# A change to a kernel

A Trainium2 kernel in raw Bass. Each change is traced through the code before it is run; then its result is given, and at the end why.

## The inputs

From the reference program:

~~~python
D_MODEL = 1024
BATCH = 1
SEQ = 256
DEPTH = 2
HEAD_DIM = 64
BRANCH_WIDTH = 512
N_BRANCH = 4
SSM_HEADS = 8
SSM_HEAD_DIM = 64
SSM_INNER = SSM_HEADS * SSM_HEAD_DIM
SSM_GROUPS = 2
SSM_STATE = 128
SSM_CONV = 4
SSM_CHUNK = 256
SSM_CONV_CH = SSM_INNER + 2 * SSM_GROUPS * SSM_STATE
FOX_HEADS = 8
MOBA_HEADS = 8
MOBA_BLOCK = 256
MOBA_TOPK = 3
MOBA_Q_BLOCK = 64
DSA_HEADS = 8
IDX_HEADS = 4
IDX_DIM = 64
DSA_TOPK = 256
Q_BLOCK = 128
ROPE_THETA = 10000.0
FFN_HIDDEN = -(-8 * D_MODEL // (3 * 256)) * 256
EPS = 1e-6
IN_SPLITS = (
    SSM_INNER, SSM_INNER, SSM_GROUPS * SSM_STATE, SSM_GROUPS * SSM_STATE, SSM_HEADS,
    FOX_HEADS * HEAD_DIM, FOX_HEADS * HEAD_DIM, FOX_HEADS * HEAD_DIM, FOX_HEADS,
    MOBA_HEADS * HEAD_DIM, MOBA_HEADS * HEAD_DIM, MOBA_HEADS * HEAD_DIM,
    DSA_HEADS * HEAD_DIM, DSA_HEADS * HEAD_DIM, DSA_HEADS * HEAD_DIM,
    IDX_HEADS * IDX_DIM, IDX_DIM, IDX_HEADS,
)
D_IN = sum(IN_SPLITS)
CTX_LEN = 256
GRID_W = 64
A_HEADS = 4
def setup_inputs(seed=0):
    out = dict(first_inputs(seed))
    for name, value in second_inputs(seed + 1).items():
        if name != "x":
            out[name + "_2"] = value
    return out
def setup_inputs(seed=0):
    import zlib
    import numpy as np
    out = dict(_drawn_inputs(seed))
    spreads = {}
    factors = {'b_gate': 4.639,
     'norm1_g_2': 3.804,
     'ln_v_g_2': 6.679,
     'ln_v_b_2': 8.0,
     'b_s_2': 8.0,
     'q_norm_g_2': 8.0,
     'k_norm_g_2': 8.0,
     'lam_q1_2': 3.173,
     'lam_k1_2': 197.168,
     'lam_q2_2': 6.094,
     'lam_k2_2': 189.168,
     'subln_g_2': 5.692,
     'conv_b_2': 8.0,
     'ln_c_g_2': 8.0,
     'ln_c_b_2': 37.693,
     'ffn_conv_b_2': 8.0,
     'norm2_g_2': 3.944}
    for name, (base, spread) in spreads.items():
        noise = np.random.default_rng([zlib.crc32(name.encode()), seed]).standard_normal(out[name].shape)
        drawn = base * np.exp(spread * noise) if base else spread * noise
        out[name] = jnp.asarray(drawn.astype(out[name].dtype))
    for name, factor in factors.items():
        out[name] = (out[name] * factor).astype(out[name].dtype)
    return out
~~~

## The kernel

This version passes the check below. Parts that the changes do not touch are left out, as marked.

~~~python
import math
from contextlib import ExitStack
import numpy as np
import concourse.bass as bass
from concourse import mybir
ALU = mybir.AluOpType
ACT = mybir.ActivationFunctionType
F32 = mybir.dt.float32
F32R = mybir.dt.float32r
AX_X = mybir.AxisListType.X
P = 128
D = 1024
KD = D // P
SEQ = 256
DEPTH = 2
EPS = 1e-6
NEG = -1e30
NW = 512
# ... lines 19 to 21 left out
C_Z, C_XBC, C_DT = 0, 512, 1536
# ... lines 23 to 34 left out
B_HEADS, B_V, B_QK = 4, 128, 64
C_Q, C_K, C_V, C_C = 512, 1024, 1536, 2048
IN_COLS = 2560
C_CONV = 31
PADC = C_CONV // 2
MODS = 6
RING_W, RING_S, AHEAD = 4, 4, 3
OPERAND_AT, OPERAND_STEP = 384, 512
SLAB_K = 2
# ... lines 44 to 46 left out
class Step:
    def __init__(self, kind, n=None, gain=None, x=None, sums0=None, out0=None, used=None, src=None, col=None,
                 waits=None, dst=None, kt=None, bank=None, hi=None, blocks=None, s=None, weight=None, layer=None, row=None,
                 w=None, act=None, tiles=None, banks=None, first=None, last=None, c=None, a=None, evac=None, turned=None,
# ... lines 51 to 57 stand in the diff
        self.w, self.act, self.tiles, self.banks, self.first, self.last, self.c, self.a, self.evac = w, act, tiles, banks, first, last, c, a, evac
        self.turned, self.ready, self.l, self.bank_t, self.xs, self.h, self.q, self.sums, self.ybanks = turned, ready, l, bank_t, xs, h, q, sums, ybanks
# ... lines 60 to 65 stand in the diff
        self.steps = []
        self.uses = [0] * 8
# ... lines 68 to 70 left out
        self.free = FREE_BANKS
        self.slabs = []
# ... lines 73 to 80 left out
    def misc(self):
        return self.bank(self.free[self.tick("free_turn") % len(self.free)])
# ... lines 83 to 90 left out
    def tick(self, name, n=1):
        self.count[name] = self.count.get(name, 0) + n
        return self.count[name]
    def now(self, name):
        return self.count.get(name, 0)
    def add(self, kind, **k):
        st = Step(kind=kind, **k)
        self.steps.append(st)
        return st
def warm(pl, n):
    return Step(kind="warm", n=n, waits=[("psum_free7", pl.uses[7])])
def drained(*banks):
    return [(f"psum_free{b}", k + 1) for b, k in banks]
# ... lines 104 to 111 left out
def weave(slabs, others):
    out, i = [], 0
    for at, st in others:
        while i < min(at, len(slabs)):
            out.append(slabs[i])
            i += 1
        out.append(st)
    return out + slabs[i:]
def riding(slabs, att, splits):
# ... lines 121 to 130 stand in the diff
            banks.append(pl.gemm_bank())
        for at, k in enumerate(order):
            n = min(SLAB_K, nk - k)
            last = at == len(order) - 1
            st = Step(kind="slab", s=len(pl.slabs), weight=weight, layer=layer, row=row0 + k, n=n, col=col0 + a, w=w,
                      act=act, kt=kt0 + k, tiles=tiles, banks=banks, first=at == 0, last=last, c=c, a=a, evac=evac,
                      turned=turned, **more)
            st.ready = []
            if c == 0 and hasdict:
# ... lines 140 to 151 stand in the diff
                    st.after = mod_ride(pl, pl.mod_bank)
                elif pl.mod_since % pl.mod_every == pl.mod_gap:
                    st.after = mod_reader(pl, pl.mod_bank)
            elif (pl.mod_queue or pl.mod_last) and tiles == 2 and st.s >= 3 * RING_W:
                if pl.mod_queue and at % 4 == 0 and at + 3 < len(order):
                    st.after = mod_ride(pl, pl.next_bank())
                elif at % 4 == 2:
                    st.after = mod_reader(pl, pl.next_bank())
    return steps
# ... lines 161 to 165 left out
    st = Step(kind="slab", s=len(pl.slabs), weight="w_mod_2", layer=l, c=c, evac="mod", mc=n, banks=[pl.bank(bank)],
              first=True, last=True, war=pl.mod_reads[n - 2] if n >= 2 else [])
    b, use = st.banks[0]
    st.used = (f"psum_full{b}", use + 1)
# ... lines 170 to 175 left out
    st = pl.mod_last.pop(0)
    l, c, part = st.layer, st.c, st.c // KD
    bk = pl.bank(bank)
    pl.mod_reads.append([(f"psum_full{bk[0]}", bk[1] + 1)])
    if part in (2, 5):
        return [Step(kind="mod_gate", l=l, c=c, mc=st.mc, gate=part // 3, j=c % KD, waits=drained(*st.banks), banks=[bk])]
    steps = [Step(kind="mod_cols", l=l, c=c, mc=st.mc, waits=drained(*st.banks), banks=[bk])]
    if part in (1, 4) and c % KD == KD - 1:
        steps.append(Step(kind="mod_gain", l=l, i=part // 3, waits=drained(bk)))
    return steps
def plan_first(pl):
    pl.mod_queue = [(i, c) for i in range(DEPTH) for c in MOD_COLS]
    for l in range(DEPTH):
        def split(src, col, waits, dst, kt, blocks=2):
# ... lines 190 to 194 left out
        def norm(g):
            n = pl.tick("norms")
            x0 = pl.now("x_new")
            if n > 1:
                pl.steps.append(warm(pl, 14))
            ss = [split("x", 256 * i, [("x_new", x0 - 2 + 2 * (i // 2))], "act", 2 * i) for i in range(4)]
            for st in ss:
                st.gain = g
            pl.steps += ss
            pl.add("norm", n=n, x=x0)
            return n, split_ready(ss)
# ... lines 206 to 212 left out
        nm, ready = norm(2 * l)
# ... lines 214 to 289 left out
        for st in moba:
# ... lines 291 to 298 left out
        first = len(pl.slabs)
# ... lines 300 to 303 left out
        for st in pl.slabs[first:]:
            st.pool = st.evac != "mod" and st.s % 3 == 0
        half = proj(3, 0, y[3])
# ... lines 307 to 311 left out
        nm, ready = norm(2 * l + 1)
        hidden, waiting, ups = [], [], {}
        pl.last_ffn, pl.x_ffn = len(pl.slabs), pl.now("x_new")
        for c, (a, w) in enumerate(widths(FFN)):
# ... lines 316 to 324 left out
            waiting = []
            for k in range(0, w, 2 * P):
                st = split("hb%d" % (f % 2), k, drained(*ups[c]), "hid", (a + k) // P, min(2, (w - k) // P))
                st.c = c
                waiting.append(st)
# ... lines 330 to 364 stand in the diff
        ct = Step(kind="cT", l=l, tiles=T, banks=[pl.misc(), pl.misc()])
        taps = [PADC] + [k for k in range(C_CONV) if k != PADC]
        wide = [Step(kind="c_taps", l=l, tiles=T, banks=ct.banks, n=taps[i:i + 4], last=i + 4 >= C_CONV)
# ... lines 368 to 370 left out
        for i, (g, tiles, at) in enumerate(((gq, T, 4), (gk, 4, 12))):
            more = dict(l=l, i=i, tiles=tiles, waits=landed(g), sq0=pl.now("qk_sq"))
# ... lines 373 to 376 left out
        gelu = Step(kind="gelu", l=l, tiles=T, waits=landed(ga))
        def ln(col, g, waits):
            n = pl.tick("lns")
# ... lines 380 to 388 stand in the diff
        units = [(t, h) for t in range(T) for h in range(B_HEADS)]
# ... lines 390 to 392 left out
        pl.turns = (0, 1)
# ... lines 394 to 421 left out
        pl.mod_queue = [(l, c) for c in MOD_GATES[0]]
        stream = mod_ride(pl, pl.gemm_turn()) + mod_ride(pl, pl.gemm_turn())
        for i in range(2, KD + 2):
# ... lines 425 to 430 left out
            if i == 4:
                cback = Step(kind="cback", l=l, tiles=T, banks=[pl.gemm_bank() for i in range(T // 2)])
                cln = ln(C_C, 2, drained(*cback.banks))
# ... lines 434 to 437 left out
        pl.turns = (0, 1, 2, 3)
        order = [0, 1, 6, 7, 2, 3, 4, 5]
        cols = [0, P] + [C_Q + P * i for i in range(4)] + [C_C, C_C + P]
        done = {0: drained(*agate.banks), 6: [("csilu_out", l + 1)], 2: [("subln_out", subs[-1].n)]}
# ... lines 442 to 450 stand in the diff
                    if summed:
# ... lines 452 to 465 stand in the diff
        pl.mod_every = 0
        pl.turns = (0, 1, 2, 3)
# ... lines 468 to 470 left out
SUB_EXP = 10
# ... lines 472 to 474 left out
def build(nc, A, out, second=True):
    pl = Planner()
# ... lines 477 to 479 left out
    pl.steps = [one for st in pl.steps for one in [st] + st.after]
    slabs, dense = pl.slabs, pl.dense
# ... lines 482 to 487 stand in the diff
        sems = {}
        def sem(name):
            if name not in sems:
                sems[name] = ctx.enter_context(nc.semaphore(name))
            return sems[name]
        def need(eng, waits):
            for name, value in waits:
                if value > 0:
                    eng.wait_ge(sem(name), value)
        def fill(eng, bank):
            need(eng, [(f"psum_free{bank[0]}", bank[1])])
        def filled(eng, bank):
            need(eng, [(f"psum_full{bank[0]}", bank[1] + 1)])
        def full(bank):
            return sem(f"psum_full{bank[0]}")
        def free(bank):
            return sem(f"psum_free{bank[0]}")
        wraw = sb("wraw", [P, RING_W, SLAB_K, NW])
        whi = sb("whi", [P, RING_S, SLAB_K, NW], F32R)
        wlo = sb("wlo", [P, RING_S, SLAB_K, NW], F32R)
# ... lines 508 to 511 left out
        sums = sb("sums", [P, 2])
# ... lines 513 to 517 left out
        stream = sb("stream", [P, 2])
        cond = sb("cond", [P, KD, 2])
        condm = sb("condm", [P, KD, 32])
        modrow = sb("modrow", [P, 2, P])
        sums4 = sb("sums4", [P, 4, 2])
        junk = sb("junk", [P, NW], mybir.dt.bfloat16)
        cols2 = sb("cols2", [P, DEPTH, COLS2])
        modT = sb("modT", [P, DEPTH, MODS * KD, 2])
        modg = sb("modg", [P, DEPTH, 2, KD, 2])
# ... lines 527 to 531 left out
        psum = ctx.enter_context(nc.psum_tensor("psum", [P, 8, 512], F32))
# ... lines 533 to 553 left out
        bias = sb("bias", [P, 2, NW], F32, one)
# ... lines 555 to 585 left out
        def stationary(act, kt, t, lo):
            if act == "act":
                return (act_l if lo else act_h)[:, kt, t * P:(t + 1) * P]
            if act == "hid":
                return (hid_l if lo else hid_h)[:, kt, t * P:(t + 1) * P]
            if act == "act2":
                return (act2_l if lo else act2_h)[:, kt, t * P:(t + 1) * P]
            if act == "hid2":
                return (hid2_l if lo else hid2_h)[:, kt, t * P:(t + 1) * P]
            o = 4 if act == "y1" else 0
            return (y_l if lo else y_h)[:, o + kt, t * P:(t + 1) * P]
# ... lines 597 to 613 left out
        def bank3(bk, n=2):
            return psum[:, bk[0], 0:n * SEQ].rearrange("p (k n) -> p k n", k=n)
        one.close()
        two = ctx.enter_context(ExitStack())
        act2_h = sb("act2_h", [P, KD, 4 * P], F32R, two)
        act2_l = sb("act2_l", [P, KD, 4 * P], F32R, two)
        gates2 = sb("gates2", [P, 2, 2, D], F32, two)
        with ExitStack() as own:
            hid2_h = sb("hid2_h", [P, KF, 4 * P], F32R, own)
            hid2_l = sb("hid2_l", [P, KF, 4 * P], F32R, own)
            ft = sb("ft", [P, 4, 4 * P], F32, own)
        p = sb("p", [P, 4, IN_COLS], F32, two)
        rstd4 = sb("rstd4", [P, 4], F32, two)
        diag = sb("diag", [P, 4, P], F32, two)
        kT = sb("kT", [P, B_HEADS, 4 * P], F32, two)
        qT = sb("qT", [P, B_HEADS, 4 * P], F32, two)
        rows2 = sb("rows2", [P, ROWS2], F32, two)
        wsT = sb("wsT", [P, 4, P], F32, two)
# ... lines 632 to 637 left out
        held = sb("held", [P, 4 * 4], F32, two)
# ... lines 639 to 647 left out
        mt = cacc
# ... lines 649 to 666 left out
        def tap_views(st, b, k):
            n, d = st.tiles * P, k - PADC
# ... lines 669 to 674 stand in the diff
            eng.tensor_tensor(wlo[:, i, 0:st.n, 0:st.w], wraw[:, st.s % RING_W, 0:st.n, 0:st.w],
                              whi[:, i, 0:st.n, 0:st.w].bitcast(F32), ALU.subtract).then_inc(sem(st.split[0]), 1)
# ... lines 677 to 726 left out
                                     ).then_inc(sem("ctx_landed"), 16)
# ... lines 728 to 750 left out
            sp.wait_ge(sem("x_new"), pl.now("x_new"))
# ... lines 752 to 754 left out
        def _(pool):
            steps = taps_done = 0
            def done(ins):
                nonlocal steps
                steps += 1
                ins.then_inc(sem("pool_step"), 1)
                pool.wait_ge(sem("pool_step"), steps)
            def rstds(out, ssq, width, ready):
                done(pool.tensor_scalar(out, ssq, 1.0 / width, EPS, ALU.mult, ALU.add))
                pool.tensor_tensor(out, out, minus_half[:, 0:out.shape[1]], ALU.pow).then_inc(sem(ready), 1)
            pool.memset(condm[:, :, :], 0.0).then_inc(sem("cond_zero"), 1)
# ... lines 766 to 773 stand in the diff
                        m = scr[:, t, st.j * NW:(st.j + 1) * NW]
# ... lines 775 to 778 left out
                if st.kind == "postnorm":
                    pool.wait_ge(sem("post_sums"), 4 * (st.n + 1))
                    done(pool.tensor_tensor(psums[:, :, 0], psums[:, :, 0], psums[:, :, 1], ALU.add))
# ... lines 782 to 790 stand in the diff
                        v = ssq[:, t * 16 + st.i * 8:t * 16 + st.i * 8 + 8]
# ... lines 792 to 796 left out
                if st.kind == "c_taps_slow":
                    need(pool, drained(*st.banks))
# ... lines 799 to 837 left out
        def _(act):
            taps_done = 0
            def round_slab(s):
                if s >= len(slabs) or slabs[s].evac == "mod":
                    return
                st, d = slabs[s], slabs[s].d
                act.wait_ge(sem(f"slab_landed{s % RING_W}"), 16 * (s // RING_W + 1))
                if d >= RING_S:
# ... lines 846 to 851 stand in the diff
                if st.kind == "norm" and st.n == 1:
                    for s in range(1, AHEAD):
# ... lines 854 to 861 stand in the diff
                        act.wait_ge(sem("rstd_ready"), st.i)
                        filled(act, st.banks[0])
                        nc.scalar.activation(U[:, 0, st.a:st.a + st.w], psum[:, st.banks[0][0], 0:st.w],
                                             ACT.Copy, scale=rstd[:, 0:1]).then_inc(free(st.banks[0]), 1)
                    if st.evac == "gate":
                        for t in range(2):
                            need(act, drained(st.banks[t]))
# ... lines 869 to 887 left out
                    if st.evac == "p":
                        for t in range(st.tiles):
                            filled(act, st.banks[t])
                            nc.scalar.activation(p[:, t, st.col:st.col + st.w], psum[:, st.banks[t][0], 0:st.w],
                                                 ACT.Copy).then_inc(free(st.banks[t]), 1)
                    if st.evac == "ffg":
                        for j, bk in enumerate(st.banks):
                            need(act, drained(bk))
                            v = ft[:, j, 0:st.tiles * P]
                            nc.scalar.activation(v, v, ACT.Silu).then_inc(sem("ffn_silu"), 1)
                    if st.evac == "ffv":
                        for j, bk in enumerate(st.banks):
                            need(act, drained(bk))
# ... lines 901 to 928 stand in the diff
                    nc.scalar.activation(act2_h[:, st.k, 0:n], psum[:, st.bank[0], 0:n], ACT.Copy
                                         ).then_inc(sem("split2_hi"), 1)
                if st.kind == "qk_sums":
                    need(act, st.waits)
                    for t in range(st.tiles):
                        need(act, [("qk_ssq", st.sq0 + max(0, t - 1))])
                        a = C_Q + st.i * 512
                        nc.scalar.activation(sq[:, t % 2, 0:512], p[:, t, a:a + 512], ACT.Square).then_inc(sem("qk_sq"), 1)
# ... lines 937 to 1077 left out
        def _(dve):
# ... lines 1079 to 1083 left out
            def settle():
                dve.wait_ge(sem("dve_step"), steps)
# ... lines 1086 to 1091 stand in the diff
            split_slab(0)
            for st in pl.steps:
                if st.kind == "norm" and st.n == 1:
                    for s in range(1, AHEAD):
                        split_slab(s)
# ... lines 1097 to 1104 stand in the diff
                        dve.wait_ge(sem("rstd_ready"), st.i)
                        filled(dve, st.banks[1])
# ... lines 1107 to 1133 left out
                    if st.evac == "up":
                        need(dve, drained(*st.silu) + st.war)
                        for t in range(2):
                            filled(dve, st.banks[t])
                            dve.scalar_tensor_tensor(hb[:, st.f % 2, t, 0:st.w], psum[:, st.banks[t][0], 0:st.w],
# ... lines 1139 to 1152 stand in the diff
                            filled(dve, bk)
                            kb, n = st.col // P + j, st.tiles * P
# ... lines 1155 to 1187 left out
                if st.kind == "mod_gain":
                    need(dve, st.waits)
                    i = st.i
# ... lines 1191 to 1218 stand in the diff
                    dve.tensor_tensor(act2_l[:, st.k, 0:n], psum[:, st.bank[0], 0:n], act2_h[:, st.k, 0:n].bitcast(F32),
                                      ALU.subtract).then_inc(free(st.bank), 1)
# ... lines 1221 to 1377 left out
                                                     x[:, t, a:a + NW], ALU.mult, ALU.add).then_inc(sem("x_new"), 1)
# ... lines 1379 to 1564 left out
        def _(pe):
            def dot(out, lhsT, rhs, start=True, stop=True):
# ... lines 1567 to 1572 stand in the diff
                    pe.wait_ge(sem("consts_landed"), 16 * CONSTS)
                if st.kind == "slab" and st.evac == "mod":
# ... lines 1575 to 1579 left out
                    for k in range(KD):
# ... lines 1581 to 1621 stand in the diff
                        dot(psum[:, 7, 0:P], ident[:, :], ident[:, :])
                if st.kind == "mod_cols":
                    need(pe, st.waits)
                    fill(pe, st.banks[0])
                    dot(psum[:, st.banks[0][0], 0:2], modrow[:, st.mc % 2, :], stream[:, :]).then_inc(full(st.banks[0]), 1)
                if st.kind == "mod_gate":
# ... lines 1628 to 1633 left out
                    ins.then_inc(full(bk), 1)
# ... lines 1635 to 1642 stand in the diff
                    fill(pe, st.bank)
                    for t in range(st.tiles):
                        ins = turn(psum[:, st.bank[0], t * P:(t + 1) * P], p[:, t, st.col:st.col + P])
                    ins.then_inc(full(st.bank), 1)
# ... lines 1647 to 1826 left out
    rows = np.zeros((P, 2))
# ... lines 1828 to 1835 left out
    cols = np.concatenate([f["conv_w"], f["conv_b"][:, None]], 1)
# ... lines 1837 to 1868 left out
~~~

## The check

Each version is built for the chip and then run in the instruction-level simulator with its race detector on. The run must end, and the outputs must be finite and agree with the reference within bounds. A version can fail by a data race, a semaphore race, a deadlock, NaN or inf, wrong values, a read of memory that it has not written, or a refusal by the build. The simulator fills memory that was never written with NaN and refuses most reads of bytes that still belong to an earlier tile.

## Change 1, to the kernel above

~~~diff
--- before.py
+++ after.py
@@ -51,7 +51,7 @@
                  ready=None, l=None, bank_t=None, xs=None, h=None, q=None, sums=None, ybanks=None, heads=None, g=None, br=None,
                  j=None, vcol=None, qt=None, mix=None, x0=None, f=None, war=None, silu=None, mc=None, gate=None, i=None,
                  k=None, lo=None, halves=None, sq0=None, ssq0=None, t=None, k0=None, sq=None, n0=None, pool=False, split=None,
-                 d=None, after=()):
+                 d=None, parts=None, rest=None, after=()):
         self.kind = kind
         self.n, self.gain, self.x, self.sums0, self.out0, self.used, self.src, self.col, self.waits = n, gain, x, sums0, out0, used, src, col, waits
         self.dst, self.kt, self.bank, self.hi, self.blocks, self.s, self.weight, self.layer, self.row = dst, kt, bank, hi, blocks, s, weight, layer, row
@@ -60,6 +60,7 @@
         self.heads, self.g, self.br, self.j, self.vcol, self.qt, self.mix, self.x0, self.f = heads, g, br, j, vcol, qt, mix, x0, f
         self.war, self.silu, self.mc, self.gate, self.i, self.k, self.lo, self.halves, self.sq0 = war, silu, mc, gate, i, k, lo, halves, sq0
         self.ssq0, self.t, self.k0, self.sq, self.n0, self.pool, self.split, self.d = ssq0, t, k0, sq, n0, pool, split, d
+        self.parts, self.rest, self.rounds = parts, rest, []
         self.after = list(after)
 class Planner:
     def __init__(self):
@@ -121,10 +122,12 @@
     heads = [n for n, st in enumerate(att) if st.kind == "attn_v"]
     return (slabs[:1] + att[:1] + slabs[1:2] + interleave(slabs[2:-3], att[1:heads[-1]]) + slabs[-3:-2] + att[heads[-1]:]
             + slabs[-2:-1] + splits + slabs[-1:])
-def gemm(pl, weight, layer, act, tiles, nk, col0, width, evac, row0=0, kt0=0, ready=(), turned=False, order=None, **more):
+def gemm(pl, weight, layer, act, tiles, nk, col0, width, evac, row0=0, kt0=0, ready=(), turned=False, order=None, parts=None, early=0, late=0,
+         **more):
     steps = []
     order = order or range(0, nk, SLAB_K)
     hasdict = isinstance(ready, dict)
+    held = []
     for c, (a, w) in enumerate(widths(width)):
         banks = []
         for _ in range(w // P if turned else tiles):
@@ -140,12 +143,22 @@
                 st.ready = [w for i in range(n) for w in ready.get(k + i, [])]
             elif c == 0 and at == 0:
                 st.ready = list(ready)
+            if c == 0 and at < early or a + w == width and at >= len(order) - late:
+                st.parts = parts
+                held.append(Step(kind="slab_rest", rest=st))
+                if isinstance(ready, list) and c == 0:
+                    st.ready, held[-1].ready = ([w for i in range(n) for w in half.get(k + i, [])] for half in ready)
+            elif isinstance(ready, list) and c == 0 and early:
+                st.ready = [w for half in ready for i in range(n) for w in half.get(k + i, [])]
             b, use = banks[-1]
             st.used = (f"psum_full{b}", use + 1) if last else ("slab_used", pl.tick("slab_used"))
             pl.slabs.append(st)
             st.d = len(pl.dense)
             pl.dense.append(st)
             steps.append(st)
+            if held and (last or c == 0 and at == early - 1):
+                steps += held
+                held = []
             if pl.mod_every:
                 pl.mod_since += 1
                 if pl.mod_queue and pl.mod_since % pl.mod_every == 0:
@@ -330,35 +343,54 @@
             hidden += waiting
         out = gemm(pl, "w_ffn_out", l, "hid", 2, KF, 0, D, "mix", ready=split_ready(hidden))
         pl.steps += weave(out, [(3, st) for st in waiting])
+        pl.last_out = out
         postnorm(2 * l + 1, out)
 def plan_second(pl):
     assert not pl.mod_queue and not pl.mod_last
     pl.mod_bank, pl.mod_gap, pl.turns = 7, 2, (0, 1, 2, 3)
+    def ending(root, splits):
+        last = pl.steps.pop()
+        pl.steps += [root, last] + splits[:2] + [Step(kind="res_rest", rest=last.rest)]
+        return []
     for l in range(DEPTH):
         T = 4 if l == 0 else 2
         pl.x_start[l] = pl.now("x_new")
-        def norm(i, tiles, summed):
-            n = pl.tick("norms2")
-            if not summed:
-                pl.tick("norm2_sums", 2 * tiles)
-            pl.add("norm2", n=n, tiles=tiles, x=pl.now("x_new"), sums=pl.now("norm2_sums"), first=not summed)
-            out = pl.tick("xn_out", tiles)
-            pl.steps.append(warm(pl, 40 if l == i == 0 else 24))
-            ss = [Step(kind="modsplit", l=l, i=i, k=k, tiles=tiles, bank=pl.misc(), waits=[("xn_out", out)],
-                       hi=pl.tick("split2_hi"), lo=pl.tick("mod_lo"),
-                       halves=[("mod_half", pl.tick("mod_half"))] if tiles == 4 else []) for k in range(KD)]
-            return {st.k: [("mod_lo", st.lo)] for st in ss}, between(ss)
+        def norm(i, tiles, sums, first=False, each=False):
+            n = pl.tick("roots2")
+            root = Step(kind="norm2", n=n, tiles=tiles, x=pl.now("x_new"), sums=sums, first=first)
+            out = pl.tick("xn_out", len(tiles))
+            ss = [Step(kind="modsplit", l=l, i=i, k=k, tiles=tiles, bank=pl.misc(), waits=[("xn_out", out)], lo=pl.tick("mod_lo"),
+                       q=pl.tick("mod_half"), last=each or k == KD - 2) for k in range(0, KD, 2)]
+            return root, ss, {st.k + i: [("mod_lo", st.lo)] for st in ss for i in range(2)}
         def between(ss):
-            return [(0, st) for st in ss[:5]] + [(1, st) for st in ss[5:7]] + [(2, st) for st in ss[7:]]
-        ready, ss = norm(0, 4, l > 0)
+            return [(0, st) for st in ss[:4]] + [(1, st) for st in ss[4:6]] + [(2, st) for st in ss[6:]]
+        lat, ctx = [0, 1], [2, 3]
+        now = pl.now("norm2_sums")
+        if l == 0:
+            end = pl.steps.pop()
+            at = pl.steps.index(pl.last_out[10])
+            root, c, of_ctx = norm(0, ctx, pl.tick("norm2_sums", 4), each=True)
+            pl.steps[at:at] = [Step(kind="ctx_sums", n=now)]
+            at = pl.steps.index(pl.last_out[14])
+            pl.steps[at:at] = [root]
+            root, a, of_lat = norm(0, lat, pl.tick("norm2_sums", 4), first=True)
+            pl.steps += c[:2] + [end]
+            ss = [(1, c[2]), (1, c[3]), (2, root), (3, a[0]), (3, a[1]), (4, a[2]), (5, a[3])]
+            ready = [of_ctx, of_lat]
+        else:
+            root, a, ready = norm(0, lat, now - 2)
+            ss = ending(root, a)
+            root, b, of_ctx = norm(0, ctx, now)
+            ss += [(1, a[2]), (2, a[3]), (2, root), (4, b[0]), (4, b[1]), (5, b[2]), (6, b[3])]
         pl.first_slab[l] = len(pl.slabs)
-        def project(col, tiles, ready=()):
-            return gemm(pl, "w_in_2", l, "act2", tiles, KD, col, NW, "p", ready=ready)
+        def project(col, tiles, ready=(), **more):
+            return gemm(pl, "w_in_2", l, "act2", tiles, KD, col, NW, "p", ready=ready, **more)
         def landed(*products):
             return drained(*[b for g in products for b in g[-1].banks])
-        gq = project(C_Q, T, ready)
+        gq = project(C_Q, T, ready, parts=[ctx, lat], early=3 if l == 0 else 0)
         gc = project(C_C, T)
-        gk = project(C_K, 4)
+        gk = project(C_K, 4, of_ctx if l else ())
+        moved = len(gq) - KD // SLAB_K
         ga = project(0, T)
         gv = project(C_V, 4)
         cglu = Step(kind="cglu", l=l, tiles=T, waits=landed(gc))
@@ -380,9 +412,10 @@
             more = dict(l=l, tiles=T, col=col, g=g, n=n, sq=pl.tick("ln_sq", T), waits=waits)
             return Step(kind="ln", **more), Step(kind="ln_scale", **more)
         aln = ln(A_W, 0, [("gelu_out", l + 1)])
-        others = ss + [(8, cglu), (9, ct)] + list(zip((9, 10, 11, 12, 16, 17, 18, 19), wide))
+        others = [(8, cglu), (9, ct)] + list(zip((9, 10, 11, 12, 16, 17, 18, 19), wide))
         others += [(10 + n, st) for n, st in enumerate(slow)]
         others += qk + [(16, qkt), (16, gelu), (18, aln[0]), (19, aln[1])]
+        others = ss + [(at + moved, st) for at, st in others]
         others.sort(key=lambda v: v[0])
         pl.steps += weave(gq + gc + gk + ga + gv, others)
         att, subs, pending = [], [], []
@@ -442,9 +475,9 @@
         ss = [Step(kind="ysplit", l=l, k=k, col=cols[k], tiles=T, bank=pl.misc(), waits=done.get(k, []),
                    hi=pl.tick("split2_hi")) for k in order]
         def residual(weight, act, nk, g, ready, summed, others=(), order=None):
-            out = gemm(pl, weight, l, act, T, nk, 0, D, "res", ready=ready, g=g, order=order)
+            out = gemm(pl, weight, l, act, T, nk, 0, D, "res", ready=ready, g=g, order=order, parts=[lat, ctx],
+                       late=3 if T == 4 else 0)
             for st in out:
-                st.first = st.first
                 if st.last:
                     st.x0, st.sums, st.l = pl.now("x_new"), pl.now("norm2_sums"), summed
                     pl.tick("x_new", T)
@@ -452,14 +485,26 @@
                         pl.tick("norm2_sums", T)
             pl.steps += weave(out, others)
         residual("w_out_2", "act2", KD, 0, {st.k: drained(st.bank) for st in ss}, True, between(ss), order[::SLAB_K])
-        ready, ss = norm(1, T, True)
+        now = pl.now("norm2_sums")
+        if T == 4:
+            root, a, ready = norm(1, lat, now - 2)
+            ss = ending(root, a)
+            root, b, of_ctx = norm(1, ctx, now)
+            ready = [ready, of_ctx]
+            ss += [(1, a[2]), (2, a[3]), (2, root), (3, b[0]), (3, b[1]), (4, b[2]), (5, b[3])]
+        else:
+            hot = warm(pl, 24)
+            root, a, ready = norm(1, lat, now)
+            pl.steps += [root, hot]
+            ss = [(0, a[0]), (0, a[1]), (1, a[2]), (2, a[3])]
         pl.mod_queue, pl.mod_every, pl.mod_since = [(l, c) for c in MOD_GATES[1]], 5, 0
         base = pl.now("hid_lo")
         pl.turns, pl.gemm_banks = tuple(range(7)), 0
         for c, (a, w) in enumerate(widths(FFN)):
             n0 = pl.now("hid_lo")
             for weight, evac in (("w_gate_2", "ffg"), ("w_val_2", "ffv")):
-                pl.steps += weave(gemm(pl, weight, l, "act2", T, KD, a, w, evac, ready=ready, turned=True, n0=n0), ss)
+                pl.steps += weave(gemm(pl, weight, l, "act2", T, KD, a, w, evac, ready=ready, turned=True, n0=n0,
+                                       parts=[lat, ctx], early=3 if T == 4 and c == 0 and weight == "w_gate_2" else 0), ss)
                 ready = ss = ()
             pl.tick("hid_lo", w // P)
         assert not pl.mod_queue and not pl.mod_last
@@ -482,6 +527,16 @@
     for st in dense:
         name = "slab_split_pool" if st.pool else "slab_split"
         st.split = (name, pl.tick(name))
+    used, waiting = -1, []
+    for st in pl.steps:
+        if st.kind == "slab":
+            waiting.append(st.s + AHEAD)
+        if st.kind in ("slab", "slab_rest"):
+            while waiting and (waiting[0] >= len(slabs) or slabs[waiting[0]].evac == "mod" or slabs[waiting[0]].d - RING_S <= used):
+                st.rounds.append(waiting.pop(0))
+            of = st.rest or st
+            if of.evac != "mod" and (st.rest or not st.parts):
+                used = of.d
     with ExitStack() as ctx:
         def sb(name, shape, dt=F32, stack=ctx):
             return stack.enter_context(nc.sbuf_tensor(name, shape, dt))
@@ -669,6 +724,11 @@
             o, src = (c[:, b, 0:n].rearrange("p (s n) -> p s n", n=SEQ) for c in (cacc, cin))
             to, fr = slice(max(0, -d), SEQ - max(0, d)), slice(max(0, d), SEQ + min(0, d))
             return o[:, :, to], src[:, :, fr], ctap(st.l, b, k)
+        def turned_rows(st):
+            m = p[:, 3, 0:2 * NW] if st.l == st.i == 0 else mt[:, :, :].rearrange("p a n -> p (a n)")
+            m = m[:, (st.lo % 2) * NW:(st.lo % 2 + 1) * NW].rearrange("p (k n) -> p k n", k=2)
+            a = st.tiles[0] * P
+            return m, lambda rows: rows[:, st.k:st.k + 2, a:a + SEQ]
         def lower_halves(eng, st):
             eng.wait_ge(sem("slab_rounded"), st.d + 1)
             i = st.d % RING_S
@@ -766,8 +826,9 @@
             done(pool.memset(minus_half[:, :], -0.5))
             pool.wait_ge(sem("consts_landed"), 16 * CONSTS)
             for st in pl.steps:
-                if st.kind == "slab" and st.s + AHEAD < len(slabs) and slabs[st.s + AHEAD].pool:
-                    lower_halves(pool, slabs[st.s + AHEAD])
+                for s in st.rounds:
+                    if s < len(slabs) and slabs[s].pool:
+                        lower_halves(pool, slabs[s])
                 if st.kind == "slab" and st.evac == "proj" and st.last and st.br:
                     for t in range(2):
                         need(pool, drained(st.banks[t]))
@@ -782,9 +843,9 @@
                     rstds(prstd[:, :], psums[:, :, 0], D, "prstd_ready")
                 if st.kind == "norm2":
                     pool.wait_ge(sem("norm2_sums"), st.sums)
-                    n = st.tiles
-                    done(pool.tensor_tensor(rstd4[:, 0:n], sums4[:, 0:n, 0], sums4[:, 0:n, 1], ALU.add))
-                    rstds(rstd4[:, 0:n], rstd4[:, 0:n], D, "rstd2_ready")
+                    r = slice(st.tiles[0], st.tiles[-1] + 1)
+                    done(pool.tensor_tensor(rstd4[:, r], sums4[:, r, 0], sums4[:, r, 1], ALU.add))
+                    rstds(rstd4[:, r], rstd4[:, r], D, "rstd2_ready")
                 if st.kind == "qk_sums":
                     for t in range(st.tiles):
                         pool.wait_ge(sem("qk_ssq"), st.sq0 + t + 1)
@@ -846,6 +907,12 @@
                     need(act, [dense[d - RING_S].used])
                 nc.scalar.activation(whi[:, d % RING_S, 0:st.n, 0:st.w], wraw[:, s % RING_W, 0:st.n, 0:st.w],
                                      ACT.Copy).then_inc(sem("slab_rounded"), 1)
+            def residual_squares(st, tiles):
+                for t in tiles:
+                    act.wait_ge(sem("x_new"), st.x0 + t + 1)
+                    need(act, [("norm2_sums", st.sums + max(0, t - 1))])
+                    nc.scalar.activation(ft[:, 2 + t % 2, :], x[:, t, st.a:st.a + st.w], ACT.Square,
+                                         accum_out=sums4[:, t, st.c:st.c + 1]).then_inc(sem("norm2_sums"), 1)
             act.wait_ge(sem("start_landed"), 16 * 3)
             round_slab(0)
             for st in pl.steps:
@@ -854,8 +921,9 @@
                         round_slab(s)
                 if st is conv_first:
                     act.wait_ge(sem("params_landed"), 16 * PARAMS)
+                for s in st.rounds:
+                    round_slab(s)
                 if st.kind == "slab":
-                    round_slab(st.s + AHEAD)
                     if not st.last:
                         continue
                     if st.evac == "u":
@@ -901,28 +969,36 @@
                             nc.scalar.activation(hid2_h[:, st.col // P + j, 0:st.tiles * P], ft[:, j, 0:st.tiles * P],
                                                  ACT.Copy).then_inc(sem("hid_hi"), 1)
                     if st.evac == "res" and st.l:
-                        for t in range(st.tiles):
-                            act.wait_ge(sem("x_new"), st.x0 + t + 1)
-                            need(act, [("norm2_sums", st.sums + max(0, t - 1))])
-                            nc.scalar.activation(ft[:, 2 + t % 2, :], x[:, t, st.a:st.a + st.w], ACT.Square,
-                                                 accum_out=sums4[:, t, st.c:st.c + 1]).then_inc(sem("norm2_sums"), 1)
+                        residual_squares(st, st.parts[0] if st.parts else range(st.tiles))
+                if st.kind == "res_rest" and st.rest.l:
+                    residual_squares(st.rest, st.rest.parts[1])
                 if st.kind == "cond":
                     act.wait_ge(sem("cond_zero"), 1)
                     act.wait_ge(sem("params_landed"), 16 * PARAMS)
                     nc.scalar.activation(condm[:, :, 0:2], cond[:, :, :], ACT.Silu).then_inc(sem("cond_silu"), 1)
-                if st.kind == "norm2":
-                    if st.first:
-                        act.wait_ge(sem("ctx_landed"), 16)
-                        for i, (t, c) in enumerate(((2, 0), (2, 1), (3, 0), (3, 1), (0, 0), (1, 0), (0, 1), (1, 1))):
-                            need(act, [("x_new", st.x + i - 7)] if t < 2 else [])
-                            need(act, [("norm2_sums", i)])
-                            nc.scalar.activation(junk[:, :], x[:, t, c * NW:(c + 1) * NW], ACT.Square,
-                                                 accum_out=sums4[:, t, c:c + 1]).then_inc(sem("norm2_sums"), 1)
+                if st.kind == "ctx_sums":
+                    act.wait_ge(sem("ctx_landed"), 16)
+                    for i, (t, c) in enumerate(((2, 0), (2, 1), (3, 0), (3, 1))):
+                        need(act, [("norm2_sums", st.n + i)])
+                        nc.scalar.activation(junk[:, :], x[:, t, c * NW:(c + 1) * NW], ACT.Square,
+                                             accum_out=sums4[:, t, c:c + 1]).then_inc(sem("norm2_sums"), 1)
+                if st.kind == "norm2" and st.first:
+                    for i, (t, c) in enumerate(((0, 0), (1, 0), (0, 1), (1, 1))):
+                        need(act, [("x_new", st.x + i - 3), ("norm2_sums", st.sums + i - 4)])
+                        nc.scalar.activation(junk[:, :], x[:, t, c * NW:(c + 1) * NW], ACT.Square,
+                                             accum_out=sums4[:, t, c:c + 1]).then_inc(sem("norm2_sums"), 1)
                 if st.kind == "modsplit":
-                    need(act, st.halves + drained(st.bank))
-                    n = st.tiles * P
-                    nc.scalar.activation(act2_h[:, st.k, 0:n], mt[:, st.k % 2, 0:n], ACT.Copy
-                                         ).then_inc(sem("split2_hi"), 1)
+                    m, h = turned_rows(st)
+                    act.wait_ge(sem("mod_ready"), 2 * st.l + st.i + 1)
+                    filled(act, st.bank)
+                    need(act, [("mod_lo", st.lo - 2)])
+                    i, k = st.tiles[0] // 2, st.k + 1
+                    nc.scalar.activation(m[:, 1, :], psum[:, st.bank[0], SEQ:2 * SEQ], ACT.Identity,
+                                         scale=modg[:, st.l, st.i, k, i:i + 1], bias=modT[:, st.l, 24 * st.i + k, i:i + 1]
+                                         ).then_inc(sem("mod_own"), 1)
+                    act.wait_ge(sem("mod_own"), st.q)
+                    act.wait_ge(sem("mod_half"), st.q)
+                    nc.scalar.activation(h(act2_h), m, ACT.Copy).then_inc(free(st.bank), 1)
                 if st.kind == "ysplit":
                     filled(act, st.bank)
                     n = st.tiles * P
@@ -1086,6 +1162,21 @@
             def split_slab(s):
                 if s < len(slabs) and slabs[s].evac != "mod" and not slabs[s].pool:
                     lower_halves(dve, slabs[s])
+            def residual_sum(st, tiles):
+                for t in tiles:
+                    bk = st.banks[t]
+                    filled(dve, bk)
+                    need(dve, [("x_new", st.x0 + max(0, t - 1))])
+                    r, c = ft[:, t % 2, 0:st.w], slice(st.a, st.a + st.w)
+                    dve.tensor_tensor(r, psum[:, bk[0], 0:st.w], gates2[:, st.g, t // 2, c], ALU.mult
+                                      ).then_inc(free(bk), 1)
+                    need(dve, drained(bk))
+                    dve.tensor_tensor(x[:, t, c], x[:, t, c], r, ALU.add).then_inc(sem("x_new"), 1)
+            def lower_rows(st):
+                m, h = turned_rows(st)
+                need(dve, drained(st.bank))
+                dve.tensor_tensor(h(act2_l), m, h(act2_h).bitcast(F32), ALU.subtract).then_inc(sem("mod_lo"), 1)
+            held_rows = None
             step(dve.memset(work[:, :, :], 0.0))
             settle()
             dve.wait_ge(sem("start_landed"), 16 * 3)
@@ -1097,8 +1188,9 @@
                 if st is conv_first:
                     dve.wait_ge(sem("consts_landed"), 16 * CONSTS)
                     dve.wait_ge(sem("params_landed"), 16 * PARAMS)
+                for s in st.rounds:
+                    split_slab(s)
                 if st.kind == "slab":
-                    split_slab(st.s + AHEAD)
                     if not st.last:
                         continue
                     if st.evac == "u":
@@ -1139,14 +1231,7 @@
                                                      rstd[:, t:t + 1], gate[:, st.f % 2, t, 0:st.w], ALU.mult, ALU.mult
                                                      ).then_inc(free(st.banks[t]), 1)
                     if st.evac == "res":
-                        for t, bk in enumerate(st.banks):
-                            filled(dve, bk)
-                            need(dve, [("x_new", st.x0 + max(0, t - 1))])
-                            r, c = ft[:, t % 2, 0:st.w], slice(st.a, st.a + st.w)
-                            dve.tensor_tensor(r, psum[:, bk[0], 0:st.w], gates2[:, st.g, t // 2, c], ALU.mult
-                                              ).then_inc(free(bk), 1)
-                            need(dve, drained(bk))
-                            dve.tensor_tensor(x[:, t, c], x[:, t, c], r, ALU.add).then_inc(sem("x_new"), 1)
+                        residual_sum(st, st.parts[0] if st.parts else range(st.tiles))
                     if st.evac == "ffg":
                         need(dve, [("hid_lo", st.n0)])
                         for j, bk in enumerate(st.banks):
@@ -1191,28 +1276,28 @@
                     dve.scalar_tensor_tensor(modg[:, st.l, i], modT[:, st.l, 24 * i + KD:24 * i + 2 * KD, :], 1.0,
                                              ng(st.l)[:, i, :].unsqueeze(2).to_broadcast([P, KD, 2]), ALU.add, ALU.mult
                                              ).then_inc(sem("mod_ready"), 1)
+                if st.kind == "res_rest":
+                    residual_sum(st.rest, st.rest.parts[1])
                 if st.kind == "norm2":
-                    need(dve, [("x_new", st.x)])
                     dve.wait_ge(sem("ctx_landed"), 16)
                     dve.wait_ge(sem("rstd2_ready"), st.n)
-                    for t in range(st.tiles):
+                    for t in st.tiles:
                         dve.tensor_scalar(diag[:, t, :], ident[:, :], rstd4[:, t:t + 1], None, ALU.mult
                                           ).then_inc(sem("xn_out"), 1)
                 if st.kind == "modsplit":
+                    m, h = turned_rows(st)
+                    i = st.tiles[0] // 2
                     dve.wait_ge(sem("mod_ready"), 2 * st.l + st.i + 1)
                     filled(dve, st.bank)
                     need(dve, [("mod_lo", st.lo - 2)])
-                    for i in range(st.tiles // 2):
-                        ins = dve.tensor_scalar(mt[:, st.k % 2, i * SEQ:(i + 1) * SEQ],
-                                                psum[:, st.bank[0], i * SEQ:(i + 1) * SEQ],
-                                                modg[:, st.l, st.i, st.k, i:i + 1],
-                                                modT[:, st.l, 24 * st.i + st.k, i:i + 1], ALU.mult, ALU.add)
-                        ins.then_inc(free(st.bank) if i == st.tiles // 2 - 1 else sem("mod_half"), 1)
-                    n = st.tiles * P
-                    for k in [st.k - 1] * (st.k > 0) + [st.k] * (st.k == KD - 1):
-                        dve.wait_ge(sem("split2_hi"), st.hi + k - st.k)
-                        dve.tensor_tensor(act2_l[:, k, 0:n], mt[:, k % 2, 0:n], act2_h[:, k, 0:n].bitcast(F32),
-                                          ALU.subtract).then_inc(sem("mod_lo"), 1)
+                    dve.tensor_scalar(m[:, 0, :], psum[:, st.bank[0], 0:SEQ], modg[:, st.l, st.i, st.k, i:i + 1],
+                                      modT[:, st.l, 24 * st.i + st.k, i:i + 1], ALU.mult, ALU.add).then_inc(sem("mod_half"), 1)
+                    if held_rows:
+                        lower_rows(held_rows)
+                    held_rows = st
+                    if st.last:
+                        lower_rows(st)
+                        held_rows = None
                 if st.kind == "ysplit":
                     n = st.tiles * P
                     dve.wait_ge(sem("split2_hi"), st.hi)
@@ -1567,6 +1652,40 @@
                 return nc.tensor.matmul(out, lhsT, rhs, start=start, stop=stop)
             def turn(out, src):
                 return nc.tensor.transpose(out, src, ident[:, :])
+            def products(st, part):
+                i = st.d % RING_S
+                for t in range(st.tiles) if part is None else st.parts[part]:
+                    bk = st.banks[t]
+                    if st.first:
+                        fill(pe, bk)
+                    out = psum[:, bk[0], 0:st.w]
+                    for k in range(st.n):
+                        hi = stationary(st.act, st.kt + k, t, False)
+                        lo = stationary(st.act, st.kt + k, t, True)
+                        dot(out, hi, whi[:, i, k, 0:st.w], st.first and k == 0, False)
+                        dot(out, hi, wlo[:, i, k, 0:st.w], False, False)
+                        ins = dot(out, lo, whi[:, i, k, 0:st.w], False, st.last and k == st.n - 1)
+                    if st.last:
+                        ins.then_inc(full(bk), 1)
+                if not st.last and part != 0:
+                    ins.then_inc(sem("slab_used"), 1)
+            def turned_products(st, part):
+                i = st.d % RING_S
+                tiles = range(st.tiles) if part is None else st.parts[part]
+                cols = slice(tiles[0] * P, (tiles[-1] + 1) * P)
+                for j, bk in enumerate(st.banks):
+                    if st.first and part != 1:
+                        fill(pe, bk)
+                    out = psum[:, bk[0], cols]
+                    for k in range(st.n):
+                        hi, lo = (w[:, i, k, j * P:(j + 1) * P] for w in (whi, wlo))
+                        dot(out, hi, act2_h[:, st.kt + k, cols], st.first and k == 0, False)
+                        dot(out, hi, act2_l[:, st.kt + k, cols], False, False)
+                        ins = dot(out, lo, act2_h[:, st.kt + k, cols], False, st.last and k == st.n - 1)
+                    if st.last and part != 0:
+                        ins.then_inc(full(bk), 1)
+                if not st.last and part != 0:
+                    ins.then_inc(sem("slab_used"), 1)
             pe.wait_ge(sem("start_landed"), 16 * 3)
             for st in pl.steps:
                 if st is conv_first:
@@ -1581,41 +1700,13 @@
                         r = 32 * (k % 4)
                         ins = dot(psum[r:r + 32, bk[0], 0:P], condm[:, k, :], w[:, k * P:(k + 1) * P], k < 4, k >= 4)
                     ins.then_inc(full(bk), 1)
-                elif st.kind == "slab" and st.turned:
-                    need(pe, st.ready)
-                    need(pe, [st.split])
-                    i, n = st.d % RING_S, st.tiles * P
-                    for j, bk in enumerate(st.banks):
-                        if st.first:
-                            fill(pe, bk)
-                        out = psum[:, bk[0], 0:n]
-                        for k in range(st.n):
-                            hi, lo = (w[:, i, k, j * P:(j + 1) * P] for w in (whi, wlo))
-                            dot(out, hi, act2_h[:, st.kt + k, 0:n], st.first and k == 0, False)
-                            dot(out, hi, act2_l[:, st.kt + k, 0:n], False, False)
-                            ins = dot(out, lo, act2_h[:, st.kt + k, 0:n], False, st.last and k == st.n - 1)
-                        if st.last:
-                            ins.then_inc(full(bk), 1)
-                    if not st.last:
-                        ins.then_inc(sem("slab_used"), 1)
                 elif st.kind == "slab":
                     need(pe, st.ready)
                     need(pe, [st.split])
-                    i = st.d % RING_S
-                    for t, bk in enumerate(st.banks):
-                        if st.first:
-                            fill(pe, bk)
-                        out = psum[:, bk[0], 0:st.w]
-                        for k in range(st.n):
-                            hi = stationary(st.act, st.kt + k, t, False)
-                            lo = stationary(st.act, st.kt + k, t, True)
-                            dot(out, hi, whi[:, i, k, 0:st.w], st.first and k == 0, False)
-                            dot(out, hi, wlo[:, i, k, 0:st.w], False, False)
-                            ins = dot(out, lo, whi[:, i, k, 0:st.w], False, st.last and k == st.n - 1)
-                        if st.last:
-                            ins.then_inc(full(bk), 1)
-                    if not st.last:
-                        ins.then_inc(sem("slab_used"), 1)
+                    (turned_products if st.turned else products)(st, 0 if st.parts else None)
+                elif st.kind == "slab_rest":
+                    need(pe, st.ready or [])
+                    (turned_products if st.rest.turned else products)(st.rest, 1)
                 if st.kind == "warm":
                     need(pe, st.waits)
                     for i in range(st.n):
@@ -1635,8 +1726,10 @@
                 if st.kind == "modsplit":
                     need(pe, st.waits)
                     fill(pe, st.bank)
-                    for t in range(st.tiles):
-                        ins = dot(psum[:, st.bank[0], t * P:(t + 1) * P], x[:, t, st.k * P:(st.k + 1) * P], diag[:, t, :])
+                    for i in range(2):
+                        for t in st.tiles:
+                            o = i * SEQ + (t - st.tiles[0]) * P
+                            ins = dot(psum[:, st.bank[0], o:o + P], x[:, t, (st.k + i) * P:(st.k + i + 1) * P], diag[:, t, :])
                     ins.then_inc(full(st.bank), 1)
                 if st.kind == "ysplit":
                     need(pe, st.waits)
~~~

### Trace

1. Hunks in order.
   - `Step` gains `parts`, `rest` and `rounds`.
   - `gemm` can split slabs into a part 0 and a later `slab_rest` for part 1.
   - `plan_second`: `norm` is divided into a latent half (tiles 0,1) and a context half (tiles 2,3). `modsplit` now covers two k-tiles per step. `residual` gets `late=3`; `gq` and the first `w_gate_2` product get `early=3`.
   - `build` computes `rounds`, which decides when each slab is rounded and split.
   - `turned_rows` picks scratch in `p[:, 3]` or `mt`.
   - Pool takes `rounds` and row ranges of `rstd4`.
   - ACT gets `residual_squares`, `ctx_sums`, and its own half of `modsplit` with `mod_own`.
   - DVE gets `residual_sum`, `lower_rows` and `held_rows`.
   - PE gets `products`, `turned_products` and `slab_rest`.

2. Ring slots. Can the deferred part 1 deadlock the four slots of `whi`/`wlo`? Take a four-slab product with dense indices d..d+3, the first three split, and `used = d-1`.
   - Slab 0 queues d+3; d+3-4 = d-1, so it rounds.
   - Slabs 1 and 2 queue d+4 and d+5; d and d+1 exceed `used`, so both are held.
   - `slab_rest` 0 tests before it updates, so it rounds nothing, then sets `used = d`.
   - `slab_rest` 1 releases d+4, and `slab_rest` 2 releases d+5.
   
   ACT's wait on `dense[d - RING_S].used` for d+4 is met by `slab_used` from rest 0, which precedes rest 1 on PE. `if not st.last and part != 0` increments once per slab, in plan order. No cycle.

3. Late split of `residual`, T=4, KD=8: four slabs per column block.
   - In the last block, slabs 1, 2 and 3 are split. Slab 0 runs whole, so `fill` happens once per bank.
   - `products` gives each tile t its own `st.banks[t]`, so lat and ctx accumulate in different banks.
   - `full(bk)` for lat comes with part 0, for ctx with the rest. `residual_sum` over `parts[0]` waits only for lat.
   - `norm(…, lat, now - 2)`: column block 0 gives four increments of `norm2_sums`, block 1 gives two for lat, then two for ctx. `now - 2` is therefore reached exactly after lat's second block.

4. `gq` at l=0, parts `[ctx, lat]`, `early=3`. Steps are s0, s1, s2, rest0, rest1, rest2, s3.
   - `ss` places root and a[0], a[1] before rest0, a[2] before rest1, a[3] before rest2.
   - DVE lowers a[0] when it meets a[1], a[1] at a[2], a[2] at a[3], and a[3] at once since `k == KD - 2`. Each rest finds its `mod_lo` already scheduled.
   - Products again sit in separate banks per tile, so the split is sound here.

5. `modsplit` scratch. Does ACT or DVE overwrite `m` too soon? Two slots alternate with `st.lo % 2`, and both engines wait `("mod_lo", st.lo - 2)`, the lowering that last read that slot. DVE's `lower_rows` waits `drained(st.bank)`, posted by ACT's copy, which itself waits `mod_own` and `mod_half`. The scratch and `act2_h` are ordered among these steps.

6. `modsplit` PSUM reads. DVE reads `psum[:, st.bank[0], 0:SEQ]` and ACT reads `SEQ:2 * SEQ` of the same bank, all 128 partitions. Each waits for `mod_ready`, `filled` and `mod_lo`; nothing orders one read against the other. The Trainium skill, in PSUM — Partial Sum Buffer, states that ScalarE and VectorE reads of one bank and quadrant raise a collision even at disjoint columns. This is a real exposure on the chip. Whether the detector reports two reads that touch disjoint bytes is not shown, so it stays a possible fault.

7. Early use of second-half memory. The context `norm2` and c[0], c[1] now run before the last postnorm, writing `rstd4`, `diag`, `act2_h` and `p[:, 3]`, which lie over buffers of the closed stack `one`. The removed `need(dve, [("x_new", st.x)])` went with this. The deciding layout, and the last readers of those buffers, are in left-out lines, so no finding rests on it.

8. `turned_products`, first `w_gate_2` block, T=4, parts `[lat, ctx]`, `early=3`. Here `out = psum[:, bk[0], cols]`: lat is columns 0:256 and ctx columns 256:512 of the same bank j. The two parts share one 2 KiB bank and all four quadrants. Slab order on PE is again p0 of slabs 0, 1, 2; rest0, rest1, rest2; slab 3 whole.
   - Slab 0 part 0, k=0: `start` is True on columns 0:256. Bits for the bank are cleared, then set on 0:256.
   - Slabs 1 and 2 part 0 add. Columns 0:256 hold k-tiles 0 to 5.
   - rest0: `st.rest` is slab 0, so `st.first and k == 0` is True again, now on columns 256:512. `fill` is skipped for part 1, but `start` is not.
   - rest1 and rest2 add onto 256:512.
   - Slab 3, `parts` None: `cols` is 0:512 with start False.

9. What do slab 3's bits say? The same page states that a `first_mm` matmul clears the bits over the whole bank in the quadrants it writes, whichever columns it names, and that a later matmul without it overwrites where the bit is clear. After rest0, columns 0:256 have clear bits and old data. Slab 3's first dot (`hi` with `act2_h`, k-tile 6) therefore overwrites columns 0:256 and sets their bits; its following dots add. Lat ends with k-tiles 6 and 7 only, and k-tiles 0 to 5 are lost. Context columns keep all eight.

10. Can anything restore the lat sums? Before slab 3 no step re-adds lat, and all dots of slab 3 carry start False. The old code issued one `start` over 0:n per bank, so the hazard is new. It hits every bank of the first `w_gate_2` block at l=0, on every schedule, because PE completes matmuls in program order. `ft` then takes `Silu` of truncated gates, and rows 0 to 255 of `hid2` carry the error into x. All values stay finite, and no wait depends on data.

11. Weighing. The lost partial sums in `turned_products` are certain and large, a quarter of the contraction kept for the latent rows. The unordered ACT and DVE reads of one bank in `modsplit` are met earlier, but count only if read pairs are flagged. The ring, the waits and the counts close. The forecast is a run that ends with finite but wrong outputs.

Verdict before the run: it gives wrong values (chance of passing: 17 in 100).

### Result

The version failed with a data race.

~~~text
PsumBankConflict: PSUM bank conflict (core 0): Activation READ(psum) and the earlier DVE READ(psum) both use PSUM bank 7, partitions 0-31, and nothing orders them: the earlier instruction is DVE instruction #1166 and engine Activation is only synchronized with DVE instructions through #1160.
Prior Instruction I-8320 : DVE TensorScalarPtr wait:S[psum_full7]>=78 out=[dt.float32@p_set+8192:[[10240, 128], [1, 256]]] in=[dt.float32@psum_set+3584:[[4096, 128], [1, 256]], dt.float32@modg_set+1:[[64, 128], [1, 1]], dt.float32@modT_set+1:[[192, 128], [1, 1]]] op0=AluOpType.mult reverse0=False op1=AluOpType.add reverse1=False apply_transpose=False is_tensor_scalar_addr=False is_scalar_tensor_tensor=False is_tensor_tensor_scan=False negate_second_output=False  update:S[mod_half]++1
Current Instruction I-4244 : ACT Activation wait:S[psum_full7]>=78 out=[dt.float32@p_set+8448:[[10240, 128], [1, 256]]] in=[dt.float32@psum_set+3840:[[4096, 128], [1, 256]], dt.float32@modT_set+3:[[192, 128], [1, 1]], dt.float32@modg_set+3:[[64, 128], [1, 1]], 0] func=ActivationFunctionType.Identity  update:S[mod_own]++1
~~~

## Trying a fix

Step 6 found this: bank 7 is read by DVE #1166 (columns 0:256) and by ACT I-4244 (256:512), both after `psum_full7>=78`, with ACT synchronized only through #1160. ACT needs `mod_half` before its read. Steps 8 to 10 found a second fault: part 1's `start`, also mended.

~~~diff
--- before.py
+++ after.py
@@ -993,4 +993,5 @@
                     filled(act, st.bank)
                     need(act, [("mod_lo", st.lo - 2)])
+                    act.wait_ge(sem("mod_half"), st.q)
                     i, k = st.tiles[0] // 2, st.k + 1
                     nc.scalar.activation(m[:, 1, :], psum[:, st.bank[0], SEQ:2 * SEQ], ACT.Identity,
@@ -998,5 +999,4 @@
                                          ).then_inc(sem("mod_own"), 1)
                     act.wait_ge(sem("mod_own"), st.q)
-                    act.wait_ge(sem("mod_half"), st.q)
                     nc.scalar.activation(h(act2_h), m, ACT.Copy).then_inc(free(st.bank), 1)
                 if st.kind == "ysplit":
@@ -1680,5 +1680,5 @@
                     for k in range(st.n):
                         hi, lo = (w[:, i, k, j * P:(j + 1) * P] for w in (whi, wlo))
-                        dot(out, hi, act2_h[:, st.kt + k, cols], st.first and k == 0, False)
+                        dot(out, hi, act2_h[:, st.kt + k, cols], st.first and k == 0 and part != 1, False)
                         dot(out, hi, act2_l[:, st.kt + k, cols], False, False)
                         ins = dot(out, lo, act2_h[:, st.kt + k, cols], False, st.last and k == st.n - 1)
~~~

DVE posts `mod_half` before it lowers held rows or waits on ACT, so moving the wait adds no cycle and orders the reads. Part 0's start clears the whole bank, so part 1 overwrites columns 256:512 without a start, and slab 3 adds to both halves. The remaining risk is early use of `act2_h` or `p[:, 3]` over older buffers, whose layout is left out. A pass is more likely than not. Chance of passing: 77 in 100.

The patched version failed with a data race.

~~~text
RaceCondition: Single-core race (core 0)
WRITE(diag) without proper synchronization with prior op READ(hid2_h) which is PE instruction #8561, but this WRITE is only synchronized with PE instructions through #8548.
Prior Instruction I-21547 :  PE Matmult out=[dt.float32@psum_set+1024:[[4096, 128], [1, 512]]] in=[dt.float32r@whi_set+1024:[[4096, 128], [1, 512]], dt.float32r@hid2_h_set+10496:[[11264, 128], [1, 128]]] start_tensor_calc=False stop_tensor_calc=False tile_size=(128, 128) tile_position=(0, 0) 
[cut]
~~~

### A second try, on top of the first

The first fault is gone; another that it hid now shows. `p` holds 4 x 2560 = 10240 elements and starts likely where `hid2_h` did, so `rstd4` puts `diag` a few elements past 10240 and its latent half ends a few elements past 10496. The message's `hid2_h_set+10496` is k-tile 20, tile 2: the first context dot of the last `slab_rest` (#8561). `ending` puts `root` before that step, and `norm2` waits only for latent sums, so DVE, synchronized through #8548, writes a few columns that PE still reads. The removed wait on `x_new` had covered every tile. A repair must keep the early latent write off context columns. Declaring `diag` before `rstd4` aligns it at 10240: its latent half covers only latent columns, already read. `rstd4` then lies on latent columns of k-tile 21. A wait for the rest would undo the early start.

~~~diff
--- before.py
+++ after.py
@@ -679,6 +679,6 @@
             ft = sb("ft", [P, 4, 4 * P], F32, own)
         p = sb("p", [P, 4, IN_COLS], F32, two)
+        diag = sb("diag", [P, 4, P], F32, two)
         rstd4 = sb("rstd4", [P, 4], F32, two)
-        diag = sb("diag", [P, 4, P], F32, two)
         kT = sb("kT", [P, B_HEADS, 4 * P], F32, two)
         qT = sb("qT", [P, B_HEADS, 4 * P], F32, two)
~~~

No space is added and `kT` stays in place. The latent `diag` ends at 10496, and the full latent banks order those reads before DVE's write. The scratch writes of `modsplit` follow PE's last rest through `filled`. Risks are Pool's earlier write at 10752 over an unseen first-half buffer, and another overlay race later in the run. Chance of passing: 72 in 100.

The patched version passed the check.

The run confirms the two orders together: reads of bank 7 through `mod_half`, and the latent `diag` write clear of context columns. It does not test `and part != 1` alone, and the patched version was not run on a chip. The patch cures the faults. It gives up the overlap of the ACT and DVE reads in `modsplit` and keeps the early latent start. That `p` starts where `hid2_h` did, and that `diag` began a few elements past the end of `p`, are inferred from the order and shapes of the printed declarations. The message shows that `diag` and `hid2_h` share bytes, but it does not print the address of `diag`.

## Why change 1 failed

The rule for the first fault is the Trainium skill's, on its PSUM page: two engines on one bank and quadrant collide, two reads at disjoint columns included. Before the change DVE alone read the bank in `modsplit`, and ACT copied from `mt` after DVE had freed it. The page measures wrong data for colliding reads, so a chip could return wrong values where the reads overlap.

The second race has another rule: bytes reused from a closed stack may be written only after the last read through the old buffer. When products are split into parts, a wait for the first part's sums does not cover the other part's later reads.

The trace in hindsight. Step 6 found the pair, quoted both ranges and saw that nothing orders them, then left open whether the detector reports it. The check as printed names data races without mentioning PSUM banks, but the page that step 6 cited counts reads against reads. Step 11 therefore ranked the pair as only possible, although it had noted that it is met earlier than the loss in `turned_products`.

The loss of steps 8 to 10 recounts correctly, but no run showed it by itself: the first context split comes before it, and the patched version already carries `and part != 1`.

Step 7 came close to the second race. It noted the overlay and the removed wait on `x_new`, but looked at layer 0 and the buffers of `one`. Steps 3 and 4 followed banks and counts. The overlay of `diag` on `hid2_h`, both in printed lines, was not followed into layer 1, where `ending` puts the root before the last rest. Step 11's claim that the waits close is therefore false: no wait orders the latent `diag` write after the context reads of the last rest.

To carry over. When a change divides one PSUM bank's evacuation between ACT and DVE, look for semaphore waits, direct or through other engines, that order the two reads wherever they share a 32-partition quadrant, even where their columns are disjoint, and treat a missing order as a certain fault. When it also lets a step start on half of a product, check every buffer that the step writes against what the other half still reads in the same bytes.
